# A change to a kernel

A Trainium2 kernel in raw Bass for eight cores. Each change is traced through the code before it is run; then its result is given, and at the end why.

## The inputs

From the reference program:

~~~python
D_MODEL = 1024
BATCH = 8
SEQ = 2048
DEPTH = 2
CHUNK = 64
N_MIXERS = 2
N_LAYERS_A = (DEPTH + 1) // 2
N_LAYERS_B = DEPTH // 2
RMS_EPS = 1e-6
GLA_HEADS = 4
KEY_DIM = D_MODEL // 2
VALUE_DIM = D_MODEL
HEAD_K = KEY_DIM // GLA_HEADS
HEAD_V = VALUE_DIM // GLA_HEADS
GATE_RANK = 16
GATE_NORMALIZER = 16.0
PROJ_A = 2 * KEY_DIM + 2 * VALUE_DIM + GATE_RANK
SPLITS_A = (KEY_DIM, 2 * KEY_DIM, 2 * KEY_DIM + VALUE_DIM, 2 * KEY_DIM + 2 * VALUE_DIM)
CONV_DIM = D_MODEL
CONV_WIDTH = 3
D_FF = 2816
FFN_CONV_WIDTH = 3
kernel_name = 'hybrid_gla_shortconv_convffn_trunk'
def setup_inputs(seed: int = 0) -> dict:
    key = jax.random.key(seed)
    ks = jax.random.split(key, 20)
    nrm = jax.random.normal
    f32 = jnp.float32
    d = D_MODEL
    return {
        'x': nrm(ks[0], (BATCH, SEQ, d), f32),
        'a_norm': 1.0 + 0.05 * nrm(ks[1], (N_LAYERS_A, d), f32),
        'a_w_in': nrm(ks[2], (N_LAYERS_A, d, PROJ_A), f32) * d ** -0.5,
        'a_w_gate_up': nrm(ks[3], (N_LAYERS_A, GATE_RANK, KEY_DIM), f32) * GATE_RANK ** -0.5,
        'a_b_gate': 0.1 * nrm(ks[4], (N_LAYERS_A, KEY_DIM), f32),
        'a_gn': 1.0 + 0.05 * nrm(ks[5], (N_LAYERS_A, VALUE_DIM), f32),
        'a_w_out': nrm(ks[6], (N_LAYERS_A, VALUE_DIM, d), f32) * VALUE_DIM ** -0.5,
        'b_norm': 1.0 + 0.05 * nrm(ks[7], (N_LAYERS_B, d), f32),
        'b_w_in': nrm(ks[8], (N_LAYERS_B, d, 3 * CONV_DIM), f32) * d ** -0.5,
        'b_conv': nrm(ks[9], (N_LAYERS_B, CONV_WIDTH, CONV_DIM), f32) * CONV_WIDTH ** -0.5,
        'b_w_out': nrm(ks[10], (N_LAYERS_B, CONV_DIM, d), f32) * CONV_DIM ** -0.5,
        'f_norm': 1.0 + 0.05 * nrm(ks[11], (DEPTH, d), f32),
        'f_w_up': nrm(ks[12], (DEPTH, d, 2 * D_FF), f32) * d ** -0.5,
        'f_conv': nrm(ks[13], (DEPTH, FFN_CONV_WIDTH, D_FF), f32) * FFN_CONV_WIDTH ** -0.5,
        'f_w_down': nrm(ks[14], (DEPTH, D_FF, d), f32) * D_FF ** -0.5,
        'final_norm': 1.0 + 0.05 * nrm(ks[15], (d,), f32),
    }
~~~

## The kernel

This version passes the check below. Parts that the changes do not touch are left out, as marked.

~~~python
import numpy as np
import concourse.bass as bass
import concourse.mybir as mybir
from concourse.bass_utils import run_bass_kernel_spmd
F32 = mybir.dt.float32
BF16 = mybir.dt.bfloat16
AF = mybir.ActivationFunctionType
ALU = mybir.AluOpType
D = 1024
T = 2048
NCORES = 8
KC = 8
DFF = 2816
NJ = 22
EPS = 1e-6
HEADS = 4
DK = 128
DV = 256
# ... lines 19 to 23 left out
for _name, _n in [("a_gn", 8), ("b_conv0", 8), ("b_conv1", 8), ("b_conv2", 8),
# ... lines 25 to 28 left out
NV = _c
NCONST = 128 + 128 + 2
GNORM = {"a_norm": 0, "f_norm0": 1, "b_norm": 2, "f_norm1": 3, "final_norm": 4}
NTT = T // 128
NXTM = 3
SEG = 512
A_WV, A_HA = 0, 0
A_RING, A_WQ, A_WK, A_WO = 16384, 16384, 24576, 32768
# ... lines 37 to 43 stand in the diff
    def __init__(self, sem, val):
        self.sem = sem
        self.val = val
class Buf:
    __slots__ = ("name", "w", "r")
    def __init__(self, name=""):
        self.name = name
        self.w = None
        self.r = {}
    def inherit(self, old):
        for t in ([old.w] if old.w is not None else []) + list(old.r.values()):
            if t.sem not in self.r or self.r[t.sem].val < t.val:
                self.r[t.sem] = t
class Q:
# ... lines 58 to 64 left out
    def wait(self, tok):
        if tok is None:
            return
        if self.seen.get(tok.sem, 0) >= tok.val:
            return
        self.eng.wait_ge(tok.sem, tok.val)
        self.seen[tok.sem] = tok.val
    def deps(self, reads, writes):
        for b in reads:
            self.wait(b.w)
        for b in writes:
            if b.w is not None and not (self.is_pe and b.w.sem is self.sem):
                self.wait(b.w)
            for s, t in b.r.items():
                if s is self.sem:
                    continue
                self.wait(t)
    def done(self, ins, reads, writes):
        self.n += 1
        ins.then_inc(self.sem, 1)
# ... lines 85 to 91 left out
    def op(self, reads, writes, fn):
        self.deps(reads, writes)
        return self.done(fn(), reads, writes)
class DmaQ:
# ... lines 96 to 101 left out
    def wait(self, tok):
        if tok is None:
            return
        if self.seen.get(tok.sem, 0) >= tok.val:
            return
        self.eng.wait_ge(tok.sem, tok.val)
        self.seen[tok.sem] = tok.val
    def dma(self, out, in_, reads, writes, extra_waits=(), transpose=False):
        for t in extra_waits:
            self.wait(t)
        for b in reads:
            self.wait(b.w)
        for b in writes:
            self.wait(b.w)
            for t in b.r.values():
                self.wait(t)
        k = self.i % len(self.sems)
        self.i += 1
        self.cnt[k] += 16
        sem = self.sems[k]
        if transpose:
            self.eng.dma_start_transpose(out=out, in_=in_).then_inc(sem, 16)
        else:
            self.eng.dma_start(out=out, in_=in_).then_inc(sem, 16)
        tok = Tok(sem, self.cnt[k])
        for b in reads:
            b.r[sem] = tok
        for b in writes:
            b.w = tok
            b.r = {}
        return tok
# ... lines 133 to 135 left out
        self.buf = buf
# ... lines 137 to 166 left out
class Prog:
    def __init__(self):
# ... lines 169 to 172 left out
        self.vecs_d = dt("vecs", [128, NV], F32, kind="ExternalInput").ap()
        self.consts_d = dt("consts", [128, NCONST], F32, kind="ExternalInput").ap()
        self.gam_d = dt("gam", [5, D], F32, kind="ExternalInput").ap()
        self.a_w_in = dt("a_w_in", [D, PROJ_A], F32, kind="ExternalInput").ap()
        self.a_wgu = dt("a_wgu", [17, 512], F32, kind="ExternalInput").ap()
# ... lines 178 to 182 left out
        self.out = dt("out", [T, D], F32, kind="ExternalOutput").ap()
# ... lines 184 to 187 left out
        self.sp = DmaQ(nc, nc.sync, "sp", 24)
        self.spo = DmaQ(nc, nc.sync, "spo", NTT)
        self.pool = DmaQ(nc, nc.gpsimd, "pool", NSLOT)
        self.X = nc.alloc_sbuf_tensor("X", [128, NTT, D], F32)
        self.bX = [[Buf("X%d_%d" % (i, n)) for n in range(2)] for i in range(NTT)]
        self.vecs = nc.alloc_sbuf_tensor("vecs_sb", [128, NV], F32)
        self.consts = nc.alloc_sbuf_tensor("consts_sb", [128, NCONST], F32)
# ... lines 195 to 200 stand in the diff
        self.SS = nc.alloc_sbuf_tensor("ss", [128, NXTM], F32)
        self.RST = nc.alloc_sbuf_tensor("rst", [128, NXTM], F32)
        self.XTM = [nc.alloc_sbuf_tensor("xtm%d" % i, [128, D], BF16) for i in range(NXTM)]
        self.bSS = [Buf("ss") for _ in range(NXTM)]
        self.bRST = [Buf("rst") for _ in range(NXTM)]
        self.bXTM = [Buf("xtm") for _ in range(NXTM)]
        self.nnorm = 0
        self.DEC = nc.alloc_sbuf_tensor("dec", [128, HEADS, T // CH], F32)
        self.HAL = nc.alloc_sbuf_tensor("hal", [128, 4, 2], F32)
        self.bHAL = [Buf("hal") for _ in range(4)]
        self.base = nc.sbuf_base
        nc.alloc_sbuf_tensor("arena", [128, ARENA // 2], BF16)
        self.regions = []
        self.PS = nc.alloc_psum_tensor("PS", [128, 8, 512], F32)
        self.bPS = [Buf("ps%d" % i) for i in range(8)]
# ... lines 216 to 219 left out
        self.ident = self.consts[:, 0:128]
# ... lines 221 to 223 left out
    def at(self, name, off, shape, dtype, nbuf=1):
        self._uid = self._uid + 1
        size = int(np.prod(shape[1:])) * (4 if dtype == F32 else 2)
        assert off + size <= ARENA
        t = self.nc.alloc_sbuf_tensor_at("%s_u%d" % (name, self._uid), shape, dtype, offset=self.base + off)
        bufs = [Buf(name) for _ in range(nbuf)]
        for lo, hi, old in self.regions:
            if lo < off + size and off < hi:
                for o in old:
                    for n in bufs:
                        n.inherit(o)
        self.regions.append((off, off + size, bufs))
        return t, bufs
    _uid = 0
    def bank(self, n=1, of=None):
        best = min((of or (self.pairs if n > 1 else self.singles))[::n], key=lambda b: max(self.bank_age[b:b + n]))
        for b in range(best, best + n):
            self.bank_age[b] = self.bank_clock
            self.bank_clock += 1
        return best
    def vcol(self, name, j=0):
        c = VC[name] + j
        return self.vecs[:, c:c + 1]
    def barrier(self):
        qs = [self.pe, self.act, self.dve]
        for q in qs:
            for p in qs + [self.gp]:
                if p is not q and p.n > 0:
                    q.wait(Tok(p.sem, p.n))
    def evac_alt(self, idx):
        return self.act if idx % 2 == 0 else self.dve
    def copy_on(self, q, out, in_, reads, writes):
        if q is self.act:
            return q.op(reads, writes, lambda: self.nc.scalar.copy(out, in_))
        return q.op(reads, writes, lambda: self.nc.vector.tensor_copy(out, in_))
    def load_gamma(self, name):
        g = GNORM[name] % 2
        self.sp.dma(self.GB[g][:], self.gam_d[GNORM[name]:GNORM[name] + 1, :].to_broadcast([128, D]),
                    [], [self.bGB[g]])
    def build(self):
# ... lines 264 to 272 stand in the diff
        self.load_gamma("f_norm1")
        self.sconv(lambda i: self.norm_tile("f_norm1", i))
        self.load_gamma("final_norm")
        self.ffn(1, [], self.final_tile)
        for t in self.out_toks:
            self.sp.wait(t)
        for t in self.out_toks[-1:]:
            self.pe.wait(t)
    def xn(self, kc, t, n=4):
        return self.XN[t // 8][:, kc, (t % 8) * 128:(t % 8 + n) * 128]
    def rstd_tile(self, i):
        nc = self.nc
        s = self.nnorm % NXTM
# ... lines 286 to 305 stand in the diff
        s = self.rstd_tile(i)
        ov = self.out.rearrange("(i p) d -> i p d", p=128)
        self.dve.op(self.bX[i] + [self.bRST[s], self.bGB[g]], self.bX[i], lambda: nc.vector.scalar_tensor_tensor(
            self.X[:, i, :], self.X[:, i, :], self.RST[:, s:s + 1], self.GB[g][:], ALU.mult, ALU.mult))
# ... lines 310 to 316 stand in the diff
        nc = self.nc
        rd = list(by)
        for k in range(nk):
            rd += w[k].buf
        for n in range(2):
            b = self.bank()
            def mmd():
                ins = None
                for k in range(nk):
                    ins = nc.tensor.matmul(self.PS[:, b, :], Y[:, k, yi * 128:(yi + 1) * 128],
                                           w[k].ap[:, n * 512:(n + 1) * 512],
                                           start=(k == 0), stop=(k == nk - 1))
                return ins
            self.pe.op(rd, [self.bPS[b]], mmd)
            xs = self.X[:, i, n * 512:(n + 1) * 512]
            self.dve.op([self.bPS[b], self.bX[i][n]], [self.bX[i][n]],
                        lambda: nc.vector.tensor_tensor(xs, xs, self.PS[:, b, :], ALU.add))
    def ffn(self, l, left, next_tile):
        nc = self.nc
        groups = [(0, 8), (8, 7), (15, 7)]
        wup = self.f_w_up[l].rearrange("(kc p) c -> p kc c", p=128)
        wdn = self.f_w_down[l].rearrange("(j p) c -> j p c", p=128)
        cw = lambda tap, j: self.vcol("f_conv%d%d" % (l, tap), j)
        HAL, bHAL = self.HAL, self.bHAL
        H = [None, None]
# ... lines 342 to 353 stand in the diff
        first = True
        for (g0, gn) in groups:
            jj = 0
            while jj < gn:
# ... lines 358 to 363 stand in the diff
                for p in pieces:
                    g = self.ring.load(wup[:, :, (j0 + o) * 128:(j0 + o + p) * 128], 128, [KC, p * 128])
                    u = self.ring.load(wup[:, :, DFF + (j0 + o) * 128:DFF + (j0 + o + p) * 128], 128, [KC, p * 128])
                    for q in range(p):
                        wg[o + q], wu[o + q] = (g, q), (u, q)
                    o += p
                for hh in range(2):
                    for jb in range(nb):
                        j = j0 + jb
                        s = unit % 2
                        unit += 1
                        if hh == 1 and first:
                            while left:
                                left.pop(0)()
                            first = False
                            self.attention_done()
                            H[1], bH[1] = self.at("ffn_h", A_HB, [128, 8, 1024], BF16, 8)
                        pb = self.bank(2)
                        pu = self.bank(2)
                        def mm(w, bank0):
                            blk, q = w
                            ins = None
                            for kc in range(KC):
                                for t in range(2):
                                    ins = nc.tensor.matmul(
                                        self.PS[:, bank0 + t, :], blk.ap[:, kc, q * 128:(q + 1) * 128],
                                        self.xn(kc, hh * 8 + t * 4), start=(kc == 0), stop=(kc == KC - 1))
                            return ins
                        rxn = self.bXN[hh * 8:hh * 8 + 8]
                        psg = self.PS[:, pb:pb + 2, :]
# ... lines 394 to 404 stand in the diff
                        self.act.op(bg, [bA[s]], lambda: nc.scalar.activation(a[:], psg, AF.Copy, scale=cw(2, j)))
                        self.act.op(bg, [bG[s]], lambda: nc.scalar.copy(gb[:, 2:2 + 1024], psg))
                        if hh == 0:
                            self.dve.op([], [bG[s]], lambda: nc.vector.memset(gb[:, 0:2], 0.0))
                            self.act.op([bG[s]], [bHAL[jb]], lambda: nc.scalar.copy(HAL[:, jb, :], gb[:, 1024:1026]))
                        else:
                            self.act.op([bHAL[jb]], [bG[s]], lambda: nc.scalar.copy(gb[:, 0:2], HAL[:, jb, :]))
                        self.dve.op([bG[s], bA[s]], [bA[s]], lambda: nc.vector.scalar_tensor_tensor(
# ... lines 413 to 421 stand in the diff
            last = g0 == groups[-1][0]
            for i in range(NTT):
                self.proj_tile(H[i // 8], [bH[i // 8][k] for k in range(gn)], wd, gn, i, i % 8)
                if last and i >= 1:
                    next_tile(i - 1)
            if last:
                next_tile(NTT - 1)
    def sconv(self, next_tile):
        nc = self.nc
        Y, bY = [], []
        for hh, off in ((0, A_HA), (1, A_HB)):
            t, bufs = self.at("sc_y", off, [128, KC, 1024], BF16, KC * 2)
            Y.append(t)
            bY.append(bufs)
        Cs, bC, A, bA, Bs, bB, Zb, bZ = [], [], [], [], [], [], [], []
        for i in range(2):
            for (ts, bs, off, n) in ((Cs, bC, 0, 512), (A, bA, 4096, 512), (Bs, bB, 8192, 512), (Zb, bZ, 12288, 514)):
                t, (bf,) = self.at("sc_s", A_S1 + off + i * (2048 if n == 512 else 2080), [128, n], F32)
                ts.append(t)
                bs.append(bf)
        win = self.b_w_in.rearrange("(kc p) c -> p kc c", p=128)
        wout = self.b_w_out.rearrange("(j p) c -> j p c", p=128)
        cw = lambda tap, j: self.vcol("b_conv%d" % tap, j)
        NB = 2
        for j0 in range(0, KC, NB):
# ... lines 447 to 449 left out
            for jb in range(NB):
                j = j0 + jb
                for tt in range(4):
                    s = tt % 2
                    pb = [self.bank() for _ in range(3)]
                    def mm(w, bank):
                        ins = None
                        for kc in range(KC):
                            ins = nc.tensor.matmul(self.PS[:, bank, :], w.ap[:, kc, jb * 128:(jb + 1) * 128],
                                                   self.xn(kc, tt * 4), start=(kc == 0), stop=(kc == KC - 1))
                        return ins
# ... lines 461 to 470 left out
                    self.dve.op([bC[s], self.bPS[pb[2]]], [bZ[s]], lambda: nc.vector.tensor_tensor(
                        Zb[s][:, 2:514], Cs[s][:], self.PS[:, pb[2], :], ALU.mult))
                    self.act.op([bZ[s]], [bA[s]], lambda: nc.scalar.activation(
                        A[s][:], Zb[s][:, 2:514], AF.Copy, scale=cw(2, j)))
                    self.dve.op([bZ[s], bA[s]], [bA[s]], lambda: nc.vector.scalar_tensor_tensor(
                        A[s][:], Zb[s][:, 1:513], cw(1, j), A[s][:], ALU.mult, ALU.add))
                    self.dve.op([bZ[s], bA[s]], [bA[s]], lambda: nc.vector.scalar_tensor_tensor(
                        A[s][:], Zb[s][:, 0:512], cw(0, j), A[s][:], ALU.mult, ALU.add))
                    self.dve.op([bA[s], bB[s]], [bY[tt // 2][j * 2 + tt % 2]], lambda: nc.vector.tensor_tensor(
                        Y[tt // 2][:, j, tt % 2 * 512:(tt % 2 + 1) * 512], A[s][:], Bs[s][:], ALU.mult))
        self.ring.align()
        wo = [self.ring.load(wout[kc], 128, [D]) for kc in range(KC)]
        for i in range(NTT):
            self.proj_tile(Y[i // 8], [bY[i // 8][k * 2 + i // 4 % 2] for k in range(KC)], wo, KC, i, i % 8)
            if i >= 1:
                next_tile(i - 1)
        next_tile(NTT - 1)
    def gla_start(self):
        nc = self.nc
# ... lines 490 to 505 stand in the diff
        self.Wq, self.bWq = self.at("wq", A_WQ, [128, KC, 512], BF16)
        self.Wk, self.bWk = self.at("wk", A_WK, [128, KC, 512], BF16)
        self.Wv, self.bWv = self.at("wv", A_WV, [128, 2, KC, 512], BF16, 2)
        self.Wr, self.bWr = self.at("wr", A_WR, [128, 2, KC, 512], BF16, 2)
        self.Wo, self.bWo = self.at("wo", A_WO, [128, KC, D], BF16, KC)
        o = A_S1
        self.SP, self.bSP = self.at("gl_sp", o, [128, 2, 512], F32, 2)
        o += 4096
        self.GL, (self.bGL,) = self.at("gl_gl", o, [32, SEG], BF16)
        self.WGU, (self.bWGU,) = self.at("gl_wgu", o + 1024, [32, 512], BF16)
        self.Wg, (self.bWg,) = self.at("gl_wg", o + 2048, [128, KC, 16], BF16)
        o += 2304
        self.KD, self.bKD = self.at("gl_kd", o, [128, 2, 512], BF16, 2)
        self.V, self.bV = self.at("gl_v", o + 2048, [128, 2, 1024], BF16, 4)
        self.SB, self.bSB = self.at("gl_sb", o + 6144, [128, 2, HEADS, DV], BF16, 4)
        o = A_S2
        self.QT, self.bQT = self.at("gl_qt", o, [128, 2, HEADS, SEG], BF16, 2 * HEADS)
        self.SR, self.bSR = self.at("gl_sr", o + 8192, [128, KC, SEG], BF16, KC)
        self.S, self.bS = self.at("gl_s", o + 16384, [128, 2, HEADS, DV], F32, 2 * HEADS)
# ... lines 525 to 557 stand in the diff
        ps = self.PS[:, b, :]
        def mm():
            ins = None
            for kc in range(KC):
                ins = nc.tensor.matmul(out(ps), w(kc), rhs_tile(kc), start=(kc == 0), stop=(kc == KC - 1))
            return ins
        self.pe.op(bw, [self.bPS[b]], mm)
        consume(ps, self.bPS[b])
    def seg_xn(self, sg):
        t = 8 + sg % 2 * 4
        return (lambda kc: self.xn(kc, t)), self.bXN[t:t + 4]
    def g_gate(self, sg):
        nc = self.nc
        rhs, bx = self.seg_xn(sg)
        self.dense(lambda kc: self.Wg[:, kc, :], bx + [self.bWg], rhs, lambda ps: ps[0:16, :], 512,
                   lambda ps, bp: self.act.op([bp], [self.bGL], lambda: nc.scalar.copy(self.GL[0:16, :], ps[0:16, :])))
    def g_q(self, sg, j):
        nc = self.nc
        rhs, bx = self.seg_xn(sg)
        self.dense(lambda kc: self.Wq[:, kc, j * 128:(j + 1) * 128], bx + self.bWq, rhs, lambda ps: ps, 512,
                   lambda ps, bp: self.act.op([bp], [self.bQT[sg % 2 * HEADS + j]], lambda: nc.scalar.activation(
                       self.QT[:, sg % 2, j, :], ps, AF.Copy, scale=float(DK) ** -0.5)))
    def g_r(self, sg, j):
        nc = self.nc
# ... lines 582 to 589 stand in the diff
        s = g % 2
        i = g % 4
        self.pe.op([self.bGL, self.bWGU], [self.bPS[b]], lambda: nc.tensor.matmul(
# ... lines 593 to 599 stand in the diff
        s = g % 2
        b2 = self.bank()
        self.pe.op([self.bSP[s], self.bconst], [self.bPS[b2]], lambda: nc.tensor.matmul(
            self.PS[:, b2, :], self.M1, self.SP[:, s, :], start=True, stop=True))
        b3 = self.bank()
        def mmt():
            ins = None
            for h in range(HEADS):
                ins = nc.tensor.matmul(self.PS[:, b3, h * 2:h * 2 + 2], self.SP[:, s, h * 128:(h + 1) * 128],
                                       self.M2, start=True, stop=True)
            return ins
        self.pe.op([self.bSP[s], self.bconst], [self.bPS[b3]], mmt)
        self.act.op([self.bPS[b2]], [self.bSP[s]], lambda: nc.scalar.activation(self.SP[:, s, :], self.PS[:, b2, :], AF.Exp))
        self.act.op([self.bPS[b3]], [self.bDEC[g]], lambda: nc.scalar.activation(
            self.DEC[:, :, 2 * g:2 * g + 2], self.PS[:, b3, 0:8].rearrange("p (h c) -> p h c", c=2), AF.Exp))
# ... lines 615 to 628 left out
    def g_update(self, g, hp):
        nc = self.nc
        s = g % 2
        def mmu():
            ins = None
            for h in (2 * hp, 2 * hp + 1):
                for c in range(2):
                    p = slice(c * 64, c * 64 + 64)
                    ins = nc.tensor.matmul(self.PS[:, 4 + c, (h % 2) * 256:(h % 2 + 1) * 256],
                                           self.KD[p, s, h * 128:(h + 1) * 128],
                                           self.V[p, s, h * 256:(h + 1) * 256], start=True, stop=True)
            return ins
        self.pe.op([self.bKD[s], self.bV[s * 2 + hp]], [self.bPS[4], self.bPS[5]], mmu)
        for c in range(2):
            for h in (2 * hp, 2 * hp + 1):
                self.dve.op([self.bS[(1 - c) * HEADS + h], self.bDEC[g], self.bPS[4 + c]], [self.bS[c * HEADS + h]],
                            lambda: nc.vector.scalar_tensor_tensor(
                                self.S[:, c, h, :], self.S[:, 1 - c, h, :], self.DEC[:, h, 2 * g + c:2 * g + c + 1],
                                self.PS[:, 4 + c, (h % 2) * 256:(h % 2 + 1) * 256], ALU.mult, ALU.add))
            hs = slice(2 * hp, 2 * hp + 2)
            self.copy_on(self.act, self.SB[:, c, hs, :], self.S[:, c, hs, :],
                         self.bS[c * HEADS + 2 * hp:c * HEADS + 2 * hp + 2], [self.bSB[c * 2 + hp]])
    def g_read(self, g):
        nc = self.nc
        q = g // 4 % 2
        i = g % 4
        for c in range(2):
            def mmo():
                ins = None
                for j in range(KC):
                    h, hv = j // 2, j % 2
                    ins = nc.tensor.matmul(self.PS[:, 6 + c, j * 64:(j + 1) * 64],
                                           self.SB[:, c, h, hv * 128:(hv + 1) * 128],
                                           self.QT[:, q, h, i * 128 + c * 64:i * 128 + c * 64 + 64], start=True, stop=True)
                return ins
            self.pe.op(self.bSB[c * 2:c * 2 + 2] + self.bQT[q * HEADS:(q + 1) * HEADS], [self.bPS[6 + c]], mmo)
        self.act.op([self.bPS[6], self.bPS[7]], [self.bOF[g % 2]], lambda: nc.scalar.activation(
            self.OF[:, g % 2].rearrange("p j (c t) -> p c j t", c=2),
            self.PS[:, 6:8, :].rearrange("p c (j t) -> p c j t", t=64), AF.Square))
    def g_stats(self, g):
        nc = self.nc
        b = self.bank()
        osq = self.OF[:, g % 2].rearrange("p (h v) t -> p v h t", v=2)
# ... lines 672 to 678 stand in the diff
        i = g % 4
        for c in range(2):
# ... lines 681 to 743 stand in the diff
                self.g_stats(g - 2)
            if i >= 1:
                self.g_update(g - 1, 0)
# ... lines 747 to 768 stand in the diff
        t, bufs = self.at("wring", A_RING, [128, NSLOT * 1024], BF16, 1)
        rb = [Buf("ring%d" % i) for i in range(NSLOT)]
        for i in range(4):
            rb[i].inherit(self.bWq[0])
            rb[4 + i].inherit(self.bWk[0])
        self.ring = Ring(self.pool, NSLOT, t, rb)
# ... lines 775 to 785 stand in the diff
                for o in self.bWo:
                    self.ring.bufs[i].inherit(o)
            self.pairs = tuple(range(8))
            self.singles = tuple(range(8))
def _chunkcols(v):
    v = np.asarray(v, dtype=np.float32)
    return np.ascontiguousarray(v.reshape(-1, 128).T)
# ... lines 793 to 844 left out
~~~

## The check

Each version is built for the chip and then run in the instruction-level simulator with its race detector on. The run must end, and the outputs must be finite and agree with the reference within bounds. A version can fail by a data race, a semaphore race, a deadlock, NaN or inf, wrong values, a read of memory that it has not written, or a refusal by the build. The simulator fills memory that was never written with NaN and refuses most reads of bytes that still belong to an earlier tile.

## Change 1, to the kernel above

~~~diff
--- before.py
+++ after.py
@@ -37,7 +37,7 @@
 A_WR, A_XNA = 49152, 49152
 A_XNB = 65536
 A_S1 = 81920
-A_S2, A_HB = 98560, 98560
+A_S2, A_HB = 98560, 102656
 ARENA = 129280
 class Tok:
     __slots__ = ("sem", "val")
@@ -195,6 +195,8 @@
         self.identb = nc.alloc_sbuf_tensor("identb", [128, 128], BF16)
         self.onesV = nc.alloc_sbuf_tensor("onesV", [128, 128], BF16)
         self.bconst = Buf("const")
+        self.bvecs = Buf("vecs")
+        self.bones = Buf("ones")
         self.cst = nc.alloc_sbuf_tensor("cst", [128, 2], F32)
         self.GB = [nc.alloc_sbuf_tensor("gamma%d" % i, [128, D], F32) for i in range(2)]
         self.bGB = [Buf("gb0"), Buf("gb1")]
@@ -264,9 +266,11 @@
         nc = self.nc
         self.out_toks = []
         self.gla_start()
-        for sg in range(T // SEG):
+        self.gla_first()
+        self.gla_scan(0, 8)
+        for sg in (2, 3):
             self.gla_project(sg)
-            self.gla_scan(sg)
+            self.gla_scan(4 * sg, 4)
         left = self.gla_end()
         self.load_gamma("b_norm")
         self.ffn(0, left, lambda i: self.norm_tile("b_norm", i))
@@ -286,20 +290,35 @@
         self.nnorm += 1
         self.act.op(self.bX[i], [self.bXTM[s], self.bSS[s]], lambda: nc.scalar.activation(
             self.XTM[s][:], self.X[:, i, :], AF.Square, accum_out=self.SS[:, s:s + 1]))
-        self.act.op([self.bSS[s], self.bconst], [self.bRST[s]], lambda: nc.scalar.activation(
+        self.act.op([self.bSS[s], self.bones], [self.bRST[s]], lambda: nc.scalar.activation(
             self.RST[:, s:s + 1], self.SS[:, s:s + 1], AF.Ln, bias=self.cst[:, 0:1], scale=1.0 / D))
         self.act.op([self.bRST[s]], [self.bRST[s]], lambda: nc.scalar.activation(
             self.RST[:, s:s + 1], self.RST[:, s:s + 1], AF.Exp, scale=-0.5))
         return s
-    def norm_tile(self, gname, i):
+    def norm_tile(self, gname, i, by_pe=False):
         nc = self.nc
         g = GNORM[gname] % 2
         s = self.rstd_tile(i)
         self.dve.op(self.bX[i] + [self.bRST[s], self.bGB[g]], [self.bXTM[s]], lambda: nc.vector.scalar_tensor_tensor(
             self.XTM[s][:], self.X[:, i, :], self.RST[:, s:s + 1], self.GB[g][:], ALU.mult, ALU.mult))
         t = i if gname != "a_norm" else 8 + i % 8
+        if by_pe:
+            return s, t
         self.sp.dma(self.XN[t // 8][:, :, t % 8 * 128:(t % 8 + 1) * 128], self.XTM[s][:],
                     [self.bXTM[s]], [self.bXN[t]], transpose=True)
+    def turn_pe(self, st):
+        nc = self.nc
+        s, t = st
+        b = self.bank()
+        pt = self.PS[:, b, :].bitcast(BF16).rearrange("p (k t) -> p k t", t=128)
+        def tr():
+            ins = None
+            for kc in range(KC):
+                ins = nc.tensor.transpose(pt[:, kc, :], self.XTM[s][:, kc * 128:(kc + 1) * 128], self.identb[:])
+            return ins
+        self.pe.op([self.bXTM[s], self.bones], [self.bPS[b]], tr)
+        self.copy_on(self.evac_alt(t), self.XN[t // 8][:, :, t % 8 * 128:(t % 8 + 1) * 128], pt,
+                     [self.bPS[b]], [self.bXN[t]])
     def final_tile(self, i):
         nc = self.nc
         g = GNORM["final_norm"] % 2
@@ -310,7 +329,7 @@
         self.out_toks.append(self.spo.dma(ov[i], self.X[:, i, :], self.bX[i], []))
     def rstd_from_psum(self, out, ps, bps, bout):
         nc = self.nc
-        self.act.op(bps + [self.bconst], [bout],
+        self.act.op(bps + [self.bones], [bout],
                     lambda: nc.scalar.activation(out, ps, AF.Ln, bias=self.cst[:, 0:1]))
         self.act.op([bout], [bout], lambda: nc.scalar.activation(out, out, AF.Exp, scale=-0.5))
     def proj_tile(self, Y, by, w, nk, i, yi):
@@ -342,12 +361,11 @@
         bH = [None, None]
         G, A, bG, bA = [None, None], [None, None], [None, None], [None, None]
         def scratch(s):
-            G[s], (bG[s],) = self.at("ffn_g", A_S1 + s * 8224, [128, 2 + 1024], F32)
-            A[s], (bA[s],) = self.at("ffn_a", A_S1 + s * 8224 + 4128, [128, 1024], F32)
-        def pump(n):
-            for _ in range(n):
-                if left:
-                    left.pop(0)()
+            G[s], (bG[s],) = self.at("ffn_g", A_S1 + s * 4128, [128, 2 + 1024], F32)
+            A[s], (bA[s],) = self.at("ffn_a", A_S1 + 8256 if s else A_S2, [128, 1024], F32)
+        def pump():
+            if left:
+                left.pop(0)()
         H[0], bH[0] = self.at("ffn_h", A_HA, [128, 8, 1024], BF16, 8)
         scratch(0)
         unit = 0
@@ -358,6 +376,8 @@
                 nb = min(4, gn - jj)
                 j0 = g0 + jj
                 self.ring.align()
+                if l == 0 and j0 == 4:
+                    self.pool.wait(self.bXN[NTT - 1].w)
                 pieces = [2, 2] if first and left else [nb]
                 wg, wu = {}, {}
                 o = 0
@@ -394,11 +414,7 @@
                         psu = self.PS[:, pu:pu + 2, :]
                         bg = [self.bPS[pb], self.bPS[pb + 1]]
                         bu = [self.bPS[pu], self.bPS[pu + 1]]
-                        part = -(-len(left) // (2 * (nb - jb))) if first else 0
                         self.pe.op(rxn + wg[jb][0].buf, bg, lambda: mm(wg[jb], pb))
-                        pump(part)
-                        self.pe.op(rxn + wu[jb][0].buf, bu, lambda: mm(wu[jb], pu))
-                        pump(part)
                         if G[s] is None:
                             scratch(s)
                         a, gb = A[s], G[s]
@@ -413,9 +429,12 @@
                             a[:], gb[:, 1:1025], cw(1, j), a[:], ALU.mult, ALU.add))
                         self.dve.op([bG[s], bA[s]], [bA[s]], lambda: nc.vector.scalar_tensor_tensor(
                             a[:], gb[:, 0:1024], cw(0, j), a[:], ALU.mult, ALU.add))
+                        pump()
+                        self.pe.op(rxn + wu[jb][0].buf, bu, lambda: mm(wu[jb], pu))
                         self.act.op([bA[s]], [bA[s]], lambda: nc.scalar.activation(a[:], a[:], AF.Silu))
                         self.dve.op([bA[s]] + bu, [bH[hh][jj + jb]], lambda: nc.vector.tensor_tensor(
                             H[hh][:, jj + jb, :], a[:], psu, ALU.mult))
+                        pump()
                 jj += nb
             self.ring.align()
             wd = [self.ring.load(wdn[g0 + k], 128, [D]) for k in range(gn)]
@@ -490,16 +509,15 @@
         xv = self.x.rearrange("(i p) d -> i p d", p=128)
         win = self.a_w_in.rearrange("(kc p) c -> p kc c", p=128)
         wout = self.a_w_out.rearrange("(j p) c -> j p c", p=128)
-        for i in range(4):
+        self.dve.op([], [self.bones], lambda: nc.vector.memset(self.cst[:, 0:1], EPS))
+        self.dve.op([], [self.bones], lambda: nc.vector.memset(self.cst[:, 1:2], 1.0))
+        self.dve.op([], [self.bones], lambda: nc.vector.memset(self.onesV[:], 1.0 / DV))
+        self.sp.dma(self.X[:, 0, :], xv[0], [], self.bX[0])
+        self.load_gamma("a_norm")
+        self.sp.dma(self.consts[:], self.consts_d, [], [self.bconst])
+        for i in range(1, 4):
             self.sp.dma(self.X[:, i, :], xv[i], [], self.bX[i])
-            if i == 0:
-                self.load_gamma("a_norm")
-                self.sp.dma(self.consts[:], self.consts_d, [], [self.bconst])
-                self.sp.dma(self.vecs[:], self.vecs_d, [], [self.bconst])
-        self.dve.op([], [self.bconst], lambda: nc.vector.memset(self.onesV[:], 1.0 / DV))
-        self.dve.op([], [self.bconst], lambda: nc.vector.memset(self.cst[:, 0:1], EPS))
-        self.dve.op([], [self.bconst], lambda: nc.vector.memset(self.cst[:, 1:2], 1.0))
-        self.dve.op([self.bconst], [self.bconst], lambda: nc.vector.tensor_copy(self.identb[:], self.ident))
+        self.dve.op([self.bconst], [self.bones], lambda: nc.vector.tensor_copy(self.identb[:], self.ident))
         XNB, bXNB = self.at("xnb", A_XNB, [128, KC, 1024], BF16, 8)
         self.XN = [None, XNB]
         self.bXN = [None] * 8 + bXNB
@@ -525,33 +543,90 @@
         self.RS, (self.bRS,) = self.at("gl_rs", o + 24576, [128, HEADS, 128], F32)
         self.OF, self.bOF = self.at("gl_of", o + 26624, [128, 2, KC, 128], BF16, 2)
         self.bDEC = [Buf("dec") for _ in range(NTT)]
+        sr = self.X[:, 14:16, :].rearrange("p i d -> p (i d)").bitcast(BF16).rearrange("p (j t) -> p j t", t=SEG)
+        self.SRs = [self.SR, sr, self.SR, self.SR]
+        bsr = [Buf("sr1") for _ in range(KC)]
+        self.bSRs = [self.bSR, bsr, self.bSR, self.bSR]
         self.dve.op([], [self.bWGU], lambda: nc.vector.memset(self.WGU[:], 0.0))
+        self.pool.dma(self.WGU[0:17, :], self.a_wgu, [], [self.bWGU])
+        self.pool.dma(self.Wg[:], win[:, :, 3072:3088], [], [self.bWg])
+        self.pool.dma(self.Wq[:], win[:, :, 0:512], [], self.bWq)
+        self.pool.wait(self.bX[3][0].w)
         self.dve.op([], [self.bGL], lambda: nc.vector.memset(self.GL[:], 0.0))
         self.dve.op([], [self.bGL], lambda: nc.vector.memset(self.GL[0:17, :], 1.0))
-        self.dve.op([], self.bS, lambda: nc.vector.memset(self.S[:], 0.0))
-        self.pool.dma(self.WGU[0:17, :], self.a_wgu, [], [self.bWGU])
-        self.pool.dma(self.Wg[:], win[:, :, 3072:3088], [], [self.bWg])
-        self.pool.wait(self.bX[2][0].w)
-        self.pool.dma(self.Wq[:], win[:, :, 0:512], [], self.bWq)
-        for h in range(2):
-            self.pool.dma(self.Wr[:, h], win[:, :, 2048 + h * 512:2560 + h * 512], [], [self.bWr[h]])
+        self.pool.dma(self.Wr[:, 0], win[:, :, 2048:2560], [], [self.bWr[0]])
+        for i in range(4, 8):
+            self.sp.dma(self.X[:, i, :], xv[i], [], self.bX[i])
+        self.sp.dma(self.vecs[:], self.vecs_d, [], [self.bvecs])
+        self.pool.wait(self.bX[6][0].w)
+        self.pool.dma(self.Wr[:, 1], win[:, :, 2560:3072], [], [self.bWr[1]])
         self.pool.dma(self.Wk[:], win[:, :, 512:1024], [], self.bWk)
         for h in range(2):
             self.pool.dma(self.Wv[:, h], win[:, :, 1024 + h * 512:1536 + h * 512], [], [self.bWv[h]])
-        self.late_wo = [lambda k=k: self.dve.op(
-            self.bX[8 + k] + [self.bconst], [self.bWo[k]], lambda: nc.vector.tensor_scalar(
-                self.Wo[:, k, :], self.X[:, 8 + k, :], self.vcol("a_gn", k), None, ALU.mult))
-            for k in range(KC)]
-        self.late_x = lambda: [self.sp.dma(self.X[:, i, :], xv[i], [], self.bX[i]) for i in range(8, NTT)]
+        self.sp.wait(self.bWk[0].w)
+        place = [8, 9, 10, 11, 12, 13, 8, 9]
+        def fold(k):
+            self.dve.op(self.bX[place[k]] + [self.bvecs], [self.bWo[k]], lambda: nc.vector.tensor_scalar(
+                self.Wo[:, k, :], self.X[:, place[k], :], self.vcol("a_gn", k), None, ALU.mult))
+        def stage(k):
+            self.sp.dma(self.X[:, place[k], :], wout[k], [], self.bX[place[k]])
+        def x_in(tiles):
+            for i in tiles:
+                self.sp.dma(self.X[:, i, :], xv[i], [], self.bX[i])
+        def x_last():
+            for i in (14, 15):
+                for o in bsr:
+                    for n in range(2):
+                        self.bX[i][n].inherit(o)
+            x_in((14, 15))
+        self.x_last = x_last
+        for k in range(6):
+            stage(k)
+        def late_wo():
+            for k in range(6):
+                fold(k)
+                if k < 2:
+                    stage(k + 6)
+            x_in((10, 11, 12, 13))
+            fold(6)
+            fold(7)
+            x_in((8, 9))
+        self.late_wo = late_wo
         self.wo = [WBlock(self.Wo[:, k, :], [self.bWo[k]], None) for k in range(KC)]
+    def gla_first(self):
+        st = [self.norm_tile("a_norm", i, True) for i in range(3)]
+        self.turn_pe(st[0])
+        st.append(self.norm_tile("a_norm", 3, True))
+        for i in range(1, 4):
+            self.turn_pe(st[i])
+        self.g_gate(0)
+        self.g_softplus(0)
+        self.g_q(0, 0)
+        self.g_q(0, 1)
+        self.g_softplus(1)
+        self.g_decay(0)
+        self.g_q(0, 2)
+        self.g_q(0, 3)
+        self.g_decay(1)
+        st = [self.norm_tile("a_norm", i, True) for i in range(4, 7)]
+        self.g_r(0, 0)
+        self.turn_pe(st[0])
+        st.append(self.norm_tile("a_norm", 7, True))
+        self.g_r(0, 1)
+        self.turn_pe(st[1])
+        self.g_r(0, 2)
+        self.turn_pe(st[2])
+        self.g_r(0, 3)
+        self.turn_pe(st[3])
+        for j in range(HEADS):
+            self.g_q(1, j)
+        for j in range(4):
+            self.g_r(1, j)
+        for sg in range(2):
+            for j in range(4, KC):
+                self.g_r(sg, j)
+        self.dve.op([], self.bS, lambda: self.nc.vector.memset(self.S[:], 0.0))
         self.singles = (0, 1, 2, 3)
-        for i in range(4):
-            self.norm_tile("a_norm", i)
-        self.sp.wait(self.bWk[0].w)
-        for k in range(KC):
-            self.sp.dma(self.X[:, 8 + k, :], wout[k], [], self.bX[8 + k])
-        for i in range(4, 8):
-            self.sp.dma(self.X[:, i, :], xv[i], [], self.bX[i])
     def dense(self, w, bw, rhs_tile, out, n, consume):
         nc = self.nc
         b = self.bank()
@@ -582,8 +657,8 @@
         rhs, bx = self.seg_xn(sg)
         self.dense(lambda kc: self.Wr[:, j // 4, kc, j % 4 * 128:(j % 4 + 1) * 128], bx + [self.bWr[j // 4]], rhs,
                    lambda ps: ps, 512,
-                   lambda ps, bp: self.act.op([bp], [self.bSR[j]], lambda: nc.scalar.activation(
-                       self.SR[:, j, :], ps, AF.Silu)))
+                   lambda ps, bp: self.act.op([bp], [self.bSRs[sg][j]], lambda: nc.scalar.activation(
+                       self.SRs[sg][:, j, :], ps, AF.Silu)))
     def g_softplus(self, g):
         nc = self.nc
         b = self.bank()
@@ -593,7 +668,7 @@
             self.PS[:, b, :], self.GL[:, i * 128:(i + 1) * 128], self.WGU[:, :], start=True, stop=True))
         self.act.op([self.bPS[b]], [self.bSP[s]], lambda: nc.scalar.activation(
             self.SP[:, s, :], self.PS[:, b, :], AF.Exp, scale=-1.0))
-        self.act.op([self.bSP[s], self.bconst], [self.bSP[s]], lambda: nc.scalar.activation(
+        self.act.op([self.bSP[s], self.bones], [self.bSP[s]], lambda: nc.scalar.activation(
             self.SP[:, s, :], self.SP[:, s, :], AF.Ln, bias=self.cst[:, 1:2]))
     def g_decay(self, g):
         nc = self.nc
@@ -672,7 +747,7 @@
         def mmn():
             nc.tensor.matmul(self.PS[:, b, :], self.onesV[:], osq[:, 0], start=True, stop=False)
             return nc.tensor.matmul(self.PS[:, b, :], self.onesV[:], osq[:, 1], start=False, stop=True)
-        self.pe.op([self.bOF[g % 2], self.bconst], [self.bPS[b]], mmn)
+        self.pe.op([self.bOF[g % 2], self.bones], [self.bPS[b]], mmn)
         self.rstd_from_psum(self.RS[:].rearrange("p h t -> p (h t)"), self.PS[:, b, :], [self.bPS[b]], self.bRS)
     def g_gated(self, g):
         nc = self.nc
@@ -681,63 +756,50 @@
             o = self.PS[:, 6 + c, :].rearrange("p (h v t) -> p h v t", h=HEADS, v=2)
             rs = self.RS[:, :, c * 64:(c + 1) * 64].unsqueeze(2).broadcast_to([128, HEADS, 2, 64])
             self.dve.op([self.bRS, self.bPS[6 + c]], [self.bPS[6 + c]], lambda: nc.vector.tensor_tensor(o, o, rs, ALU.mult))
-        self.dve.op([self.bPS[6], self.bPS[7]] + self.bSR, [self.bOF[g % 2]], lambda: nc.vector.tensor_tensor(
+        self.dve.op([self.bPS[6], self.bPS[7]] + self.bSRs[g // 4], [self.bOF[g % 2]], lambda: nc.vector.tensor_tensor(
             self.OF[:, g % 2].rearrange("p j (c t) -> p c j t", c=2),
             self.PS[:, 6:8, :].rearrange("p c (j t) -> p c j t", t=64),
-            self.SR[:, :, i * 128:(i + 1) * 128].rearrange("p j (c t) -> p c j t", c=2), ALU.mult))
+            self.SRs[g // 4][:, :, i * 128:(i + 1) * 128].rearrange("p j (c t) -> p c j t", c=2), ALU.mult))
     def g_out(self, g):
         self.proj_tile(self.OF[:, g % 2], [self.bOF[g % 2]], self.wo, KC, g, 0)
     def gla_project(self, sg):
         g = 4 * sg - 1
-        tail = g >= 0
-        norm = sg >= 1 and sg < 3
-        n0 = 4 * sg + 4
         self.g_gate(sg)
-        if tail:
-            self.g_stats(g - 1)
-            self.g_update(g, 0)
-        if norm:
-            self.norm_tile("a_norm", n0)
+        self.g_stats(g - 1)
+        self.g_update(g, 0)
         self.g_softplus(4 * sg)
         self.g_q(sg, 0)
-        if tail:
-            self.g_gated(g - 1)
-            self.g_update(g, 1)
-        if norm:
-            self.norm_tile("a_norm", n0 + 1)
+        self.g_gated(g - 1)
+        self.g_update(g, 1)
         self.g_q(sg, 1)
         self.g_softplus(4 * sg + 1)
-        if tail:
-            self.g_out(g - 1)
-            self.g_read(g)
-        if norm:
-            self.norm_tile("a_norm", n0 + 2)
+        self.g_out(g - 1)
+        self.g_read(g)
         self.g_q(sg, 2)
         self.g_decay(4 * sg)
-        if tail:
-            self.g_stats(g)
-        if norm:
-            self.norm_tile("a_norm", n0 + 3)
+        self.g_stats(g)
         self.g_q(sg, 3)
-        if tail:
-            self.g_gated(g)
+        self.g_gated(g)
         for j in range(KC):
             self.g_r(sg, j)
-            if j == 2 and tail:
+            if j == 2:
                 self.g_out(g)
-    def gla_scan(self, sg):
-        for i in range(4):
-            g = 4 * sg + i
-            if sg == 0 and i >= 2:
-                self.norm_tile("a_norm", 2 * i)
-                self.norm_tile("a_norm", 2 * i + 1)
-            if sg == 3:
-                if i == 0:
-                    XNA, bXNA = self.at("xna", A_XNA, [128, KC, 1024], BF16, 8)
-                    self.XN[0] = XNA
-                    self.bXN = bXNA + self.bXN[8:]
-                self.norm_tile("f_norm0", 2 * i)
-            if 1 <= i < 3:
+            if j == 4:
+                self.g_decay(4 * sg + 1)
+        if sg == 2:
+            self.x_last()
+    def gla_scan(self, g0, n):
+        norms = {2: [10], 3: [11], 4: [8], 5: [9], 8: [12], 9: [13], 10: [14], 11: [15]}
+        for g in range(g0, g0 + n):
+            i = g - g0
+            if g == 12:
+                XNA, bXNA = self.at("xna", A_XNA, [128, KC, 1024], BF16, 8)
+                self.XN[0] = XNA
+                self.bXN = bXNA + self.bXN[8:]
+            if g == 3:
+                self.g_gate(1)
+            ahead = 1 <= i < n - 1
+            if ahead:
                 self.g_softplus(g + 1)
             self.g_k(g)
             if i >= 2:
@@ -747,22 +809,24 @@
             self.g_v(g, 0)
             if i >= 2:
                 self.g_gated(g - 2)
-            if sg == 3:
-                self.norm_tile("f_norm0", 2 * i + 1)
             if i >= 1:
                 self.g_update(g - 1, 1)
+            if g >= 12:
+                self.norm_tile("f_norm0", 2 * i)
             self.g_v(g, 1)
-            if i < 3:
+            for t in norms.get(g, []):
+                self.norm_tile("a_norm", t)
+            if ahead:
                 self.g_decay(g + 1)
-            if sg == 0 and i == 1:
-                for f in self.late_wo:
-                    f()
-                self.late_x()
+            if g == 1:
+                self.late_wo()
             if i >= 2:
                 self.g_out(g - 2)
             if i >= 1:
                 self.g_read(g - 1)
-            if sg == 2 and i == 0:
+            if g >= 12:
+                self.norm_tile("f_norm0", 2 * i + 1)
+            if g == 8:
                 self.load_gamma("f_norm0")
     def gla_end(self):
         g = NTT - 1
@@ -775,11 +839,15 @@
         self.pairs = (0, 1, 2, 3)
         self.singles = (4, 5)
         def n(i):
-            return lambda: self.norm_tile("f_norm0", i)
-        return [lambda: self.g_stats(g - 1), lambda: self.g_update(g, 0), n(8), lambda: self.g_gated(g - 1),
-                lambda: self.g_update(g, 1), n(9), lambda: self.g_out(g - 1), lambda: self.g_read(g), n(10),
-                n(11), lambda: self.g_stats(g), lambda: self.g_gated(g), lambda: self.g_out(g),
-                n(12), n(13), n(14), n(15)]
+            self.norm_tile("f_norm0", i)
+        return [lambda: (self.g_stats(g - 1), self.g_update(g, 0)),
+                lambda: (self.g_gated(g - 1), self.g_update(g, 1), n(8)),
+                lambda: (self.g_out(g - 1), self.g_read(g), n(9)),
+                lambda: (self.g_stats(g), n(10)),
+                lambda: (self.g_gated(g), n(11)),
+                lambda: (self.g_out(g), n(12)),
+                lambda: (n(13), n(14)),
+                lambda: n(15)]
     def attention_done(self):
         if self.pairs != tuple(range(8)):
             for i in range(8, NSLOT):
~~~

### Trace

1. Hunks in order.
 - `A_HB` moves from 98560 to 102656. `bvecs` and `bones` split off from `bconst`.
 - `build` runs `gla_first`, `gla_scan(0, 8)`, then project and scan for sg 2 and 3.
 - `norm_tile` gains `by_pe`; `turn_pe` transposes XTM through a PSUM bank into XN.
 - `ffn`: new G/A offsets, `pump()` takes one piece, the up matmul comes after the convolution, and `pool.wait(bXN[15].w)` is added at j0 == 4.
 - `gla_start`: new load order, a second SR inside X[14:16], Wo staged through X[8..13].
 - `g_r` and `g_gated` use `SRs`. Project and scan have new schedules for softplus, decay and norms. The tail list now has 8 pieces.

2. Arena bytes.
 - G0 is 81920..86024, G1 86048..90152, A1 90176..94272, A0 98560..102656, H[1] 102656..119040 (limit 129280). None of these overlap one another.
 - Under the tail, QT is 98560..106752, with slot 1 starting at 102656. Does A0, allocated before `g_read(15)`, overwrite a live query? `g_read(15)` uses q = 15//4%2 = 1, bytes 102656 and up, while A0 ends at 102656. Slot 0 was last read by `g_read(11)`, and `inherit` carries that token.

3. G1 and A1 cover KD slot 1 (89344..90368) and V slot 1 (92416..94464), which `g_update(15, ·)` reads. Is G1 allocated too early? `scratch(1)` runs in unit 1. Unit 0 has two `pump()` calls, which pop the pieces with `g_update(g, 0)` and `g_update(g, 1)`. Their reads stand in bKD and bV when `at` inherits. SB starts at 94464, above A1. G0 covers SP and 8 bytes of GL, which no tail piece reads.

4. H[1] covers QT slot 1, SR and part of S. It is allocated at hh == 1. Units 0..3 pump 8 times, emptying all 8 pieces first. RS (123136) and OF (125184) lie above 119040. In `sconv`, the scratch ends at 81920+12288+2080+2056 = 98344 and Y[1] sits at 102656; later `at` calls inherit. Early ring loads are four of 2048 elements. The ring array is `NSLOT * 1024` bf16 elements, so that is eight slots over Wq and Wk, not Wo.

5. Tail PSUM: pairs use 0..3; singles are 4 and 5; update uses 4, 5; read and gated use 6, 7. The moved up matmul writes pair `pu`, reserved earlier, and pieces take only singles, so pb and pu survive. Every engine pair on a bank goes through `bPS`, as the collision rule of the Trainium skill's page "PSUM — Partial Sum Buffer" requires.

6. `pool.wait(self.bXN[NTT - 1].w)` at j0 == 4: can it close a cycle? The token is the SP transpose of piece `n(15)`, traced in unit 3. That chain needs Wo, OF, X and the weights loaded at j0 == 0, and those weights were issued to the pool queue before the wait. No cycle.

7. `turn_pe`: `pt` is [128, 8, 128] bf16 = 2048 bytes, one bank. Input, identity and output are bf16. The same PSUM page allows transposes in the input dtype and places 2-byte elements correctly for unit step, even length and aligned starts; each run is 128 elements at a multiple of 256 bytes. Nothing accumulates, and the next matmul there has start=True. ACT or DVE only read the bf16 bank and write SBUF. Layout: partition d within kc, free token, which matches weights `"(kc p) c -> p kc c"`.

8. XTM with three slots: tiles 0, 1, 2 take s = 0, 1, 2; `turn_pe(st[0])` precedes tile 3 (s = 0). Tiles 4, 5, 6 take 1, 2, 0 after turns 1, 2, 3. Tile 7 takes s = 1 after the turn of tile 4. ACT's Square waits the PE read through `bXTM`.

9. Constants. The DVE memsets and the identb copy write `bones`; the last token covers the earlier ones, and all readers (Ln biases, onesV, identb) name it. M1 and M2 readers name `bconst`, whose writer is now the DMA token itself. Does anyone read vecs without a wait? The fold names `bvecs`. The FFN convolution on ACT reads `cw(2, j)` naming only `bg`. DVE waited for vecs in `fold(0)` at g = 1, and ACT's f_norm0 Square waits `bX`, written by later DVE adds in `proj_tile`. Every f_conv read comes after that, so the order holds transitively.

10. Staging: `place` = 8..13, 8, 9. Stages 6 and 7 wait the reads of folds 0 and 1; x_in(10..13) waits folds 2..5; folds 6 and 7 wait their stages; x_in(8, 9) waits them. X[10] is loaded before its norm at g = 2, X[8] before g = 4. Wo is complete before `g_out(0)` at g = 2.

11. Second SR: X[14:16] has 2048 fp32 = 4096 bf16 = 8×512. No stage touches tiles 14 and 15. Its last reader is `g_gated(7)` in `gla_project(2)`; `x_last()` follows and inherits every bsr token before the DMA. X[14] is normalised at g = 10, after that load. `g_r(2, ·)` overwrites SR after gated(0..3), and `g_r(3, ·)` after gated(11).

12. XN slots are 8+i%8. Norms 10, 11, 8, 9 at g = 2, 3, 4, 5 overwrite slots of tiles 2, 3, 0, 1 after those tiles' g_v; segment-wide reads of segment 0 ended in `gla_first`. Norms 12..15 at g = 8..11 replace tiles 4..7. The per-tile reads in g_k and g_v are left out, but their `bXN` records would order the DMA. XNA replaces Wr after `g_r(3, 7)`.

13. Decay schedule. `gla_first` does softplus and decay 0, 1. g = 1..6 does softplus and decay 2..7. At g = 3, `g_gate(1)` precedes softplus(4), after softplus(3) read GL. Project(2) does 8, 9 with `g_decay(4 * sg + 1)` at j == 4; scan gives 10, 11. The same holds for 12..15. None is missing or repeated. QT slot 0 is rewritten in project(2) after read(3), slot 1 in project(3) after read(7). S is zeroed before update(0).

14. SP semaphores: 24 in rotation, and `dma` does not wait for the earlier use. Printed indices: X0 0, gamma 1, consts 2, X1..7 3..9, vecs 10, stages 11..16, stages 6 and 7 17, 18, X10..13 19..22, X8 23, X9 24. Index 24 reuses sem 0 after waiting fold 7 on DVE, which had waited X0. Index 25 (norm 10) reuses the gamma's, 26 the consts', 27, 28 X1 and X2, 29 (X14) X3's: each waits for DVE work after the old token was consumed. Index 34 reuses vecs', already waited by the folds. Indices 48 and 49 reuse those of X9 and the norm 10 transpose, consumed by norm 9 and project(2). The shared-semaphore hazard of the Trainium skill's page "DMA: Bandwidth & Descriptors" needs both DMAs in flight, which does not occur.

15. Start-up waits: pool waits X3, then X6; SP waits Wk only after issuing X4..7 and vecs. Both pool waits refer to SP DMAs issued before SP's own wait. No deadlock.

16. Gammas: f_norm0 goes to GB[1] at g = 8; b_norm goes to GB[0] after the last a_norm read at g = 11. Whether `.bitcast` on these access patterns builds is not shown by a printed line; the shapes are consistent.

17. No fault was found. The riskiest access is A0 over QT while `g_read(15)` is pending; it is closed by `q = g // 4 % 2` with A0 ending exactly at slot 1. Next is the SR copy in X[14:16], closed by the inherits in `x_last`. The forecast is a pass; the remaining doubt is in the bitcast views and the omitted lines.

Verdict before the run: it passes the check (chance of passing: 84 in 100).

### Result

The version passed the check. It also gave the right result on a Trainium2 chip.

## Why change 1 passed

A near version read memory that it had not written, or went out of bounds:

~~~text
RuntimeError: Attempt to read data for sbuf tensor gl_kd_u11_67 (id: 32) accessed memory that's potentially conflicting with
  - ffn_a_u23_3269 (line 230, 
~~~

From that version to this one:

~~~diff
--- before.py
+++ after.py
@@ -38,5 +38,5 @@
 A_XNB = 65536
 A_S1 = 81920
-A_S2, A_HB = 98560, 98560
+A_S2, A_HB = 98560, 102656
 ARENA = 129280
 class Tok:
@@ -362,6 +362,6 @@
         G, A, bG, bA = [None, None], [None, None], [None, None], [None, None]
         def scratch(s):
-            G[s], (bG[s],) = self.at("ffn_g", A_S1 + s * 8224, [128, 2 + 1024], F32)
-            A[s], (bA[s],) = self.at("ffn_a", A_S1 + s * 8224 + 4128, [128, 1024], F32)
+            G[s], (bG[s],) = self.at("ffn_g", A_S1 + s * 4128, [128, 2 + 1024], F32)
+            A[s], (bA[s],) = self.at("ffn_a", A_S1 + 8256 if s else A_S2, [128, 1024], F32)
         def pump():
             if left:
@@ -377,4 +377,6 @@
                 j0 = g0 + jj
                 self.ring.align()
+                if l == 0 and j0 == 4:
+                    self.pool.wait(self.bXN[NTT - 1].w)
                 pieces = [2, 2] if first and left else [nb]
                 wg, wu = {}, {}
@@ -810,9 +812,9 @@
             if i >= 1:
                 self.g_update(g - 1, 1)
-            for t in norms.get(g, []):
-                self.norm_tile("a_norm", t)
             if g >= 12:
                 self.norm_tile("f_norm0", 2 * i)
             self.g_v(g, 1)
+            for t in norms.get(g, []):
+                self.norm_tile("a_norm", t)
             if ahead:
                 self.g_decay(g + 1)
~~~

The easiest break is new FFN scratch laid over attention tiles that the tail still reads. `KD` is 88320..90368, and `g_update(15, ·)` reads slot 1, 89344..90368. The near version put A0 at `A_S1 + s * 8224 + 4128`, 86048..90144. Unit 0 writes it on ACT before its first `pump()` pops `g_update(g, 0)`. The message names that pair: a read of `gl_kd` against `ffn_a`.

Here `A_S1 + 8256 if s else A_S2` puts A0 at 98560..102656, exactly QT slot 0, last read by `g_read(11)`; `g_read(15)` reads slot 1. `A_HB` rises to 102656 to clear A0. G1 (86048..90152) and A1 (90176..94272) do cover KD and V slot 1, but unit 0's two pumps have already traced both updates.

The rule is from the code and the message: `inherit` orders a new tile after earlier recorded accesses, and cannot protect a read traced after the overwrite.

The near version likely had a second fault, not isolated by a run. Its `norm_tile("a_norm", t)` stood before `g_v(g, 1)`, so at g = 2 and 3 norms 10 and 11 would refill the XN slots of tiles 2 and 3 before that last value projection. The body of `g_v` is left out.

The trace in hindsight. The forecast was right. Steps 2 and 3 decided it: A0 ends at 102656 where QT slot 1 begins, and unit 0 pops both updates before `scratch(1)`. Step 12 closes the norm placement with tiles refilled only "after those tiles' g_v", though it rests partly on left-out reads in `g_k` and `g_v`. Step 17 named A0 over QT as riskiest; the near run shows the same tile failing over KD when placed lower. The result settles step 16's doubt on `.bitcast`, and the chip run gave the right result as well.

To carry over. When deferred attention work is interleaved with a phase that reuses its arena, compute the bytes of each new scratch tile and check that every deferred reader of those bytes is traced before the tile inherits the old tokens (in `at`), and so before its first write. Check likewise that a refill of a rotating activation slot follows the last projection of the tile it holds.
